# A change to a kernel

A Trainium2 kernel in Tile. Each change is traced through the code before it is run; then its result is given, and at the end why.

## The inputs

From the reference program:

~~~python
D_MODEL = 2048
BATCH = 1
SEQ = 256
DEPTH = 2
HEAD_DIM = 128
N_HEADS_TOTAL = D_MODEL // HEAD_DIM
N_FOX = N_HEADS_TOTAL // 2
N_DIFF = N_HEADS_TOTAL - N_FOX
FOX_WIDTH = N_FOX * HEAD_DIM
DIFF_WIDTH = N_DIFF * HEAD_DIM
MIX_WIDTH = FOX_WIDTH + DIFF_WIDTH
DIFF_QK_DIM = HEAD_DIM // 2
D_FF = 4 * D_MODEL
ROPE_THETA = 500000.0
ROT_DIM = DIFF_QK_DIM // 4
BLOCK_Q = 128
ALPHA = (2.0 * DEPTH) ** 0.25
BETA = (8.0 * DEPTH) ** -0.25
LN_EPS = 1e-5
RMS_EPS = 1e-5
ADA_SCALE = 0.5
_SIZES = [FOX_WIDTH, FOX_WIDTH, FOX_WIDTH, N_FOX, DIFF_WIDTH, DIFF_WIDTH, DIFF_WIDTH]
IN_COLS = sum(_SIZES)
_SPLITS = [int(v) for v in np.cumsum(_SIZES)[:-1]]
kernel_name = "hybrid_fox_diffattn_deepnorm_adaln"
_drawn_inputs = setup_inputs
def setup_inputs(seed: int = 0) -> dict:
    key = jax.random.key(seed)
    ks = jax.random.split(key, 20)
    f32 = jnp.float32
    x = jax.random.normal(ks[0], (BATCH, SEQ, D_MODEL), f32)
    c = jax.random.normal(ks[1], (BATCH, D_MODEL), f32)
    positions = jnp.broadcast_to(jnp.arange(SEQ, dtype=jnp.int32)[None, :], (BATCH, SEQ))
    w_ada = jax.random.normal(ks[2], (DEPTH, D_MODEL, 6 * D_MODEL), f32) * (ADA_SCALE * D_MODEL ** -0.5)
    b_ada = jax.random.normal(ks[3], (DEPTH, 6 * D_MODEL), f32) * 0.02
    col_scale = jnp.concatenate([
        jnp.ones((2 * FOX_WIDTH,), f32), jnp.full((FOX_WIDTH,), BETA, f32),
        jnp.ones((N_FOX + 2 * DIFF_WIDTH,), f32), jnp.full((DIFF_WIDTH,), BETA, f32)])
    w_in = jax.random.normal(ks[4], (DEPTH, D_MODEL, IN_COLS), f32) * (D_MODEL ** -0.5) * col_scale
    b_f = 2.0 + 0.5 * jax.random.normal(ks[5], (DEPTH, N_FOX), f32)
    lambda_q1 = jax.random.normal(ks[6], (DEPTH, DIFF_QK_DIM), f32) * 0.1
    lambda_k1 = jax.random.normal(ks[7], (DEPTH, DIFF_QK_DIM), f32) * 0.1
    lambda_q2 = jax.random.normal(ks[8], (DEPTH, DIFF_QK_DIM), f32) * 0.1
    lambda_k2 = jax.random.normal(ks[9], (DEPTH, DIFF_QK_DIM), f32) * 0.1
    subln_g = 1.0 + 0.02 * jax.random.normal(ks[10], (DEPTH, HEAD_DIM), f32)
    w_o = jax.random.normal(ks[11], (DEPTH, MIX_WIDTH, D_MODEL), f32) * (MIX_WIDTH ** -0.5) * BETA
    ln1_g = 1.0 + 0.02 * jax.random.normal(ks[12], (DEPTH, D_MODEL), f32)
    ln1_b = 0.02 * jax.random.normal(ks[13], (DEPTH, D_MODEL), f32)
    w_up = jax.random.normal(ks[14], (DEPTH, D_MODEL, D_FF), f32) * (D_MODEL ** -0.5)
    w_down = jax.random.normal(ks[15], (DEPTH, D_FF, D_MODEL), f32) * (D_FF ** -0.5) * BETA
    ln2_g = 1.0 + 0.02 * jax.random.normal(ks[16], (DEPTH, D_MODEL), f32)
    ln2_b = 0.02 * jax.random.normal(ks[17], (DEPTH, D_MODEL), f32)
    return {"x": x, "c": c, "positions": positions, "w_ada": w_ada, "b_ada": b_ada,
            "w_in": w_in, "b_f": b_f, "lambda_q1": lambda_q1, "lambda_k1": lambda_k1,
            "lambda_q2": lambda_q2, "lambda_k2": lambda_k2, "subln_g": subln_g,
            "w_o": w_o, "ln1_g": ln1_g, "ln1_b": ln1_b, "w_up": w_up, "w_down": w_down,
            "ln2_g": ln2_g, "ln2_b": ln2_b}
def setup_inputs(seed=0):
    import zlib
    import numpy as np
    out = dict(_drawn_inputs(seed))
    spreads = {}
    factors = {'b_f': 198.592,
     'lambda_q1': 39.584,
     'lambda_k1': 4.29,
     'lambda_q2': 7.972,
     'lambda_k2': 4.619,
     'subln_g': 8.0}
    for name, (base, spread) in spreads.items():
        noise = np.random.default_rng([zlib.crc32(name.encode()), seed]).standard_normal(out[name].shape)
        drawn = base * np.exp(spread * noise) if base else spread * noise
        out[name] = __import__('jax').numpy.asarray(drawn.astype(out[name].dtype))
    for name, factor in factors.items():
        out[name] = (out[name] * factor).astype(out[name].dtype)
    return out
~~~

## The kernel

This version passes the check below.

~~~python
import math
from contextlib import ExitStack
import numpy as np
import concourse.bass as bass
import concourse.tile as tile
from concourse import mybir
from concourse.masks import make_identity
from concourse._compat import with_exitstack
F32 = mybir.dt.float32
F32R = mybir.dt.float32r
I32 = mybir.dt.int32
AF = mybir.ActivationFunctionType
ALU = mybir.AluOpType
PSUM = bass.MemoryType.PSUM
P = 128
D = 2048
S = 256
NT = S // P
KT = D // P
DEPTH = 2
HD = 128
NF = 8
ND = 8
FW = NF * HD
DFF = 4 * D
GRP = 2048
ROT = 16
HALF = ROT // 2
THETA = 500000.0
ALPHA = (2.0 * DEPTH) ** 0.25
LN_EPS = 1e-5
RMS_EPS = 1e-5
BIG = 1e30
CW = 512
OFF_FQ, OFF_FK, OFF_FV = 0, FW, 2 * FW
OFF_FF = 3 * FW
OFF_DQ = OFF_FF + NF
OFF_DK = OFF_DQ + FW
OFF_DV = OFF_DK + FW
RAW_BUFS = 7
W_BUFS = 3
G_BUFS = 10
E1_BUFS = 8
E2_BUFS = 5
PASSES = [(0, 4), (4, 8), (8, 12), (12, 16)]
SKIP = 2
AHEAD = 10
TAIL = 12
OTAIL = 8
HOLD = 6
LEAD = 8
WAIT = ((50, 0), (40, 40))
GAP = 2
PREP = 3
STEP = ((2, 2), (2, 2))
RATES = ((0.8, 0.8, 1.0, 0.52, 1.2), (1.05, 0.83, 0.64, 0.17))
def lambda_init(layer):
    return 0.8 - 0.6 * math.exp(-0.3 * layer)
def short(v, bits):
    m, e = math.frexp(v)
    return math.ldexp(float(round(m * 2**bits)), e - bits)
@with_exitstack
def decoder(ctx: ExitStack, tc: tile.TileContext, x, c, positions, w_ada, b_ada, w_in, b_f,
            lambda_q1, lambda_k1, lambda_q2, lambda_k2, subln_g, w_o, ln1_g, ln1_b, w_up, w_down,
            ln2_g, ln2_b, out):
    nc = tc.nc
    const = ctx.enter_context(tc.tile_pool(name="const", bufs=1))
    big = ctx.enter_context(tc.tile_pool(name="big", bufs=1))
    wp = ctx.enter_context(tc.tile_pool(name="wp", bufs=1))
    gp = ctx.enter_context(tc.tile_pool(name="gp", bufs=1))
    sm = ctx.enter_context(tc.tile_pool(name="sm", bufs=2))
    psum = ctx.enter_context(tc.tile_pool(name="psum", bufs=4, space=PSUM))
    def bank():
        return psum.tile([P, 512], F32, tag="bank", name="bank", bufs=4)
    def mm():
        return psum.tile([P, 512], F32, tag="mm", name="mm", bufs=4)
    def g4(shape, name, dtype=F32):
        return gp.tile(shape, dtype, tag="g4", name=name, bufs=G_BUFS)
    def e1(shape, name, dtype=F32):
        return sm.tile(shape, dtype, tag="e1", name=name, bufs=E1_BUFS)
    def e2(shape, name):
        return sm.tile(shape, F32, tag="e2", name=name, bufs=E2_BUFS)
    crow = e1([KT, P], "crow")
    nc.sync.dma_start(crow, c.rearrange("b (a p) -> (b a) p", p=P))
    ident = const.tile([P, P], F32, name="ident")
    make_identity(nc, ident)
    pc = bank()
    nc.tensor.transpose(pc[:, 0:KT], crow, ident[0:KT, 0:KT])
    cact = const.tile([P, KT], F32, name="cact")
    nc.scalar.activation(cact, pc[:, 0:KT], AF.Silu)
    xacc = big.tile([P, NT, D], F32, name="xacc")
    ones = const.tile([P, P], F32, name="ones")
    nc.vector.memset(ones, 1.0)
    ones_r = const.tile([P, P], F32R, name="ones_r")
    nc.vector.tensor_copy(ones_r, ones)
    badaT = []
    for l in range(DEPTH):
        r1 = e1([96, P], "r1")
        nc.scalar.dma_start(r1, b_ada[l].rearrange("(a p) -> a p", p=P))
        pv = bank()
        nc.tensor.transpose(pv[:, 0:96], r1, ident[0:96, 0:96])
        bT = const.tile([P, 96], F32, name=f"badaT{l}")
        nc.vector.tensor_copy(bT, pv[:, 0:96])
        badaT.append(bT)
    def split_w(raw, a, b, into=None):
        if into is None:
            wh = wp.tile([P, a, b], F32R, tag="wh", name="wh", bufs=W_BUFS)
            wl = wp.tile([P, a, b], F32R, tag="wl", name="wl", bufs=W_BUFS)
        else:
            wh, wl = into
        nc.scalar.copy(wh, raw)
        nc.vector.tensor_sub(wl, raw, wh.bitcast(F32))
        return wh, wl
    def wload(src, a, b, into=None):
        raw = wp.tile([P, a, b], F32, tag="raw", name="raw", bufs=RAW_BUFS)
        nc.sync.dma_start(raw, src)
        return split_w(raw, a, b, into)
    def ada_add(acc, raw, kt, fresh):
        k = cact[:, kt:kt + 1]
        if fresh:
            nc.vector.tensor_scalar(acc, raw, k, None, ALU.mult)
        else:
            nc.vector.scalar_tensor_tensor(acc, raw, k, acc, ALU.mult, ALU.add)
    def ada_T(l, vec, kt0):
        acc = gp.tile([P, 2, CW], F32, tag="acc", name="acc", bufs=1)
        for kt in range(KT):
            raw = wp.tile([P, 2, CW], F32, tag="raw", name="rawa", bufs=RAW_BUFS)
            rows = w_ada[l, kt * P:(kt + 1) * P, :].rearrange("p (v n) -> p v n", n=D)
            nc.sync.dma_start(raw, rows[:, vec:vec + 2, kt0 * P:kt0 * P + CW])
            ada_add(acc, raw, kt, kt == 0)
            if kt < KT - 1:
                yield 1
        def finish():
            ps = bank()
            for f in range(8):
                nc.tensor.matmul(ps[:, f:f + 1], lhsT=acc[:, f // 4, (f % 4) * P:(f % 4 + 1) * P],
                                 rhs=ones[:, 0:1], start=True, stop=True)
            for i in range(2):
                s0 = (vec + i) * KT + kt0
                nc.vector.scalar_tensor_tensor(modT[l, vec + i][:, kt0:kt0 + 4], ps[:, 4 * i:4 * i + 4], float(i),
                                               badaT[l][:, s0:s0 + 4], ALU.add, ALU.add)
        pending[(l, vec, kt0)] = finish
        yield 1
    def ada_G(l, vec):
        gates[l, vec] = []
        for half in range(2):
            c0 = vec * D + half * 1024
            acc = gp.tile([P, 1024], F32, tag="acc", name="acc", bufs=1)
            nc.gpsimd.memset(acc, 0.0)
            nc.sync.dma_start(acc[0:1, :], b_ada[l:l + 1, c0:c0 + 1024])
            for kt in range(KT):
                raw = wp.tile([P, 1024], F32, tag="raw", name="rawa", bufs=RAW_BUFS)
                nc.sync.dma_start(raw, w_ada[l, kt * P:(kt + 1) * P, c0:c0 + 1024])
                ada_add(acc, raw, kt, False)
                if kt < KT - 1:
                    yield 1
            hi, lo = split_w(acc.unsqueeze(1), 1, 1024)
            g = g4([P, 1024], f"gate{l}_{vec}_{half}")
            gates[l, vec].append(g)
            def finish(g=g, hi=hi, lo=lo):
                for q in range(2):
                    qs = slice(q * CW, (q + 1) * CW)
                    ps = bank()
                    nc.tensor.matmul(ps, lhsT=ones_r, rhs=hi[:, 0, qs], start=True, stop=False)
                    nc.tensor.matmul(ps, lhsT=ones_r, rhs=lo[:, 0, qs], start=False, stop=True)
                    nc.scalar.activation(g[:, qs], ps, AF.Identity, bias=ones[:, 0:1])
            pending[(l, vec, "gate", half)] = finish
            yield 1
    modT = {}
    gates = {}
    ready = set()
    pending = {}
    side = []
    rate = [0.0, 0.0]
    later = []
    hold = [0]
    nop = lambda: None
    def want_mod(l, vec, kts=range(0, KT, 4)):
        for v in (vec, vec + 1):
            if (l, v) not in modT:
                modT[l, v] = const.tile([P, KT], F32, name=f"mod{l}_{v}")
        return [ada_T(l, vec, kt0) for kt0 in kts]
    def side_rate(per_block):
        rate[0] = per_block
    def settle(*keys):
        for k in keys or list(pending):
            if k in pending:
                pending.pop(k)()
                ready.add(k)
    def side_pop():
        settle()
        try:
            return next(side[0])
        except StopIteration:
            side.pop(0)
            return 0
    def side_step():
        rate[1] += rate[0]
        while rate[1] >= 1.0 and side:
            rate[1] -= side_pop()
        if not side:
            rate[1] = 0.0
    def side_flush():
        while side:
            side_pop()
        settle()
    def gate_part(key, half):
        side_until(key + ("gate", half))
        return gates[key][half]
    def side_until(*keys):
        while True:
            settle(*keys)
            if all(k in ready for k in keys):
                break
            side_pop()
    tasks = []
    count = [0]
    def spawn(gen, after=0):
        tasks.append([count[0] + after, gen])
    def run_tasks(now=None):
        for t in list(tasks):
            if t[0] <= count[0] or now:
                try:
                    t[0] = count[0] + next(t[1])
                except StopIteration:
                    tasks.remove(t)
    def finish_tasks():
        while tasks:
            run_tasks(True)
    def block(src, a, b, into=None):
        count[0] += 1
        run_tasks()
        settle()
        if hold[0] > 0:
            hold[0] -= 1
        else:
            side_step()
        if later:
            later.pop(0)()
        return wload(src, a, b, into)
    def mm3(o, hi, lo, wh, wl, start, stop):
        nc.tensor.matmul(o, lhsT=hi, rhs=wh, start=start, stop=False)
        nc.tensor.matmul(o, lhsT=hi, rhs=wl, start=False, stop=False)
        nc.tensor.matmul(o, lhsT=lo, rhs=wh, start=False, stop=stop)
    def proj(po, lhs, wrows, c0, kt0, kt1, first=True, last=True):
        for kb in range(kt0, kt1, 2):
            wh, wl = block(wrows(kb, 2, c0, CW), 2, CW)
            need_h(kb + AHEAD)
            for j in range(2):
                kt = kb + j
                for t in range(NT):
                    mm3(po[t], lhs(kt, 0, t), lhs(kt, 1, t), wh[:, j, :], wl[:, j, :],
                        first and kt == kt0, last and kt == kt1 - 1)
    def proj_tail(po, lhs, wrows, c0, kt0, kt1, done):
        room = big.tile([P, 4, 2, 2, CW], F32R, tag="hT", name="room")
        ws = []
        for i, kb in enumerate(range(kt0, kt1, 2)):
            ws.append(block(wrows(kb, 2, c0, CW), 2, CW, (room[:, i, 0], room[:, i, 1]) if i < 4 else None))
        for t in range(NT):
            for kt in range(kt0, kt1):
                wh, wl = ws[(kt - kt0) // 2]
                j = (kt - kt0) % 2
                mm3(po[t], lhs(kt, 0, t), lhs(kt, 1, t), wh[:, j, :], wl[:, j, :], False, kt == kt1 - 1)
            done(t)
    def rows_of(w):
        def f(kb, a, c0, n):
            return w[kb * P:(kb + a) * P, c0:c0 + n].rearrange("(a p) n -> p a n", p=P)
        return f
    mask = const.tile([P, 2, P], F32, name="mask")
    tri = const.tile([P, 2, P], F32, name="tri")
    sel = const.tile([4 * NF, NF], F32, name="sel")
    rowc = const.tile([4 * NF, 5], F32, name="rowc")
    mhalf = const.tile([P, 2], F32, name="mhalf")
    sinT = const.tile([P, NT, HALF], F32, name="sinT")
    cosT = const.tile([P, NT, HALF], F32, name="cosT")
    neglam, subg, bfb, lnT = [], [], [], []
    def constants():
        nc.gpsimd.memset(mhalf, -0.5)
        nc.gpsimd.memset(mask, 0.0)
        nc.gpsimd.affine_select(out=mask[:, 1, :], in_=mask[:, 1, :], compare_op=ALU.is_ge, fill=BIG,
                                base=0, pattern=[[-1, P]], channel_multiplier=1)
        nc.gpsimd.memset(tri, 1.0)
        nc.gpsimd.affine_select(out=tri[:, 0, :], in_=tri[:, 0, :], compare_op=ALU.is_ge, fill=0.0,
                                base=0, pattern=[[1, P]], channel_multiplier=-1)
        nc.gpsimd.memset(sel, 0.0)
        for i in range(4):
            nc.gpsimd.affine_select(out=sel, in_=sel, compare_op=ALU.not_equal, fill=1.0, base=-NF * i,
                                    pattern=[[-1, NF]], channel_multiplier=1)
        nc.gpsimd.memset(rowc, 1.0)
        for i in range(4):
            for base, sign in ((-NF * i, 1), (NF * (i + 1) - 1, -1)):
                nc.gpsimd.affine_select(out=rowc[:, i:i + 1], in_=rowc[:, i:i + 1], compare_op=ALU.is_ge,
                                        fill=0.0, base=base, pattern=[[0, 1]], channel_multiplier=sign)
        nc.gpsimd.affine_select(out=rowc[:, 4:5], in_=rowc[:, 4:5], compare_op=ALU.is_ge, fill=0.0,
                                base=-2 * NF, pattern=[[0, 1]], channel_multiplier=1)
        pos_i = const.tile([P, NT], I32, name="pos_i")
        nc.scalar.dma_start(pos_i, positions[0].rearrange("(t p) -> p t", p=P))
        pos_f = const.tile([P, NT], F32, name="pos_f")
        nc.vector.tensor_copy(pos_f, pos_i)
        inv_freq = np.float32(THETA) ** (-np.arange(0, ROT, 2, dtype=np.float32) / np.float32(ROT))
        shp = [P, NT, HALF]
        ang = const.tile(shp, F32, name="ang")
        for i in range(HALF):
            nc.vector.tensor_scalar(ang[:, :, i], pos_f, float(inv_freq[i]), None, ALU.mult)
        RND = 1.5 * 2.0**23
        turn = const.tile(shp, F32, name="turn")
        nc.vector.tensor_scalar(turn, ang, 1.0 / (2 * math.pi), None, ALU.mult)
        nc.vector.tensor_scalar(turn, turn, RND, None, ALU.add)
        nc.vector.tensor_scalar(turn, turn, -RND, None, ALU.add)
        th = const.tile(shp, F32, name="th")
        nc.vector.tensor_scalar(th, turn, RND * 2.0**11, None, ALU.add)
        nc.vector.tensor_scalar(th, th, -RND * 2.0**11, None, ALU.add)
        tl = const.tile(shp, F32, name="tl")
        nc.vector.tensor_sub(tl, turn, th)
        c1 = short(2 * math.pi, 11)
        c2 = short(2 * math.pi - c1, 11)
        c3 = 2 * math.pi - c1 - c2
        for part, coef in ((th, c1), (tl, c1), (th, c2), (tl, c2), (turn, c3)):
            nc.vector.scalar_tensor_tensor(ang, part, -coef, ang, ALU.mult, ALU.add)
        PI_IN = 3.1415925
        nc.vector.tensor_scalar(ang, ang, PI_IN, -PI_IN, ALU.min, ALU.max)
        nc.scalar.activation(sinT, ang, AF.Sin)
        nc.scalar.activation(cosT, ang, AF.Sin, scale=0.5)
        nc.vector.tensor_mul(cosT, cosT, cosT)
        nc.vector.tensor_scalar(cosT, cosT, -2.0, 1.0, ALU.mult, ALU.add)
        for l in range(DEPTH):
            dots = const.tile([P, 2], F32, name=f"dots{l}")
            for i, (a, b) in enumerate(((lambda_q1, lambda_k1), (lambda_q2, lambda_k2))):
                ta = e1([P, 64], "ta")
                tb = e1([P, 64], "tb")
                nc.scalar.dma_start(ta, a[l:l + 1, :].broadcast_to([P, 64]))
                nc.scalar.dma_start(tb, b[l:l + 1, :].broadcast_to([P, 64]))
                nc.vector.tensor_mul(ta, ta, tb)
                nc.vector.reduce_sum(dots[:, i:i + 1], ta, axis=mybir.AxisListType.X)
            ex = const.tile([P, 2], F32, name=f"ex{l}")
            nc.scalar.activation(ex, dots, AF.Exp)
            nl = const.tile([P, 1], F32, name=f"neglam{l}")
            nc.vector.tensor_sub(nl, ex[:, 1:2], ex[:, 0:1])
            nc.vector.tensor_scalar(nl, nl, -lambda_init(l), None, ALU.add)
            neglam.append(nl)
            sg = const.tile([P, 1], F32, name=f"subg{l}")
            nc.scalar.dma_start(sg, subln_g[l].rearrange("(p o) -> p o", o=1))
            nc.vector.tensor_scalar(sg, sg, 1.0 - lambda_init(l), None, ALU.mult)
            subg.append(sg)
            bf = const.tile([P, NF], F32, name=f"bf{l}")
            nc.scalar.dma_start(bf, b_f[l:l + 1, :].broadcast_to([P, NF]))
            bfb.append(bf)
            r2 = e1([64, P], "r2")
            for i, v in enumerate((ln1_g, ln1_b, ln2_g, ln2_b)):
                nc.scalar.dma_start(r2[i * KT:(i + 1) * KT], v[l].rearrange("(a p) -> a p", p=P))
            pv = bank()
            nc.tensor.transpose(pv[:, 0:64], r2, ident[0:64, 0:64])
            gT = const.tile([P, 64], F32, name=f"lnT{l}")
            nc.vector.tensor_copy(gT, pv[:, 0:64])
            lnT.append(gT)
    h_steps = [None, KT, KT]
    def need_h(upto):
        while h_steps[1] < min(upto, h_steps[2]):
            h_steps[1] = next(h_steps[0])
    def make_h(hT, A, B, kt0, kt1, coef=None):
        for k2 in range(kt0, kt1, 2):
            if coef is not None and k2 % 4 == 0:
                coef(k2)
            pt = bank().rearrange("p (a s) -> p a s", a=2)
            for j in range(2):
                for t in range(NT):
                    nc.tensor.transpose(pt[:, j, t * P:(t + 1) * P],
                                        xacc[:, t, (k2 + j) * P:(k2 + j + 1) * P], ident)
            h32 = e2([P, 2, S], "h32")
            for j in range(2):
                kt = k2 + j
                nc.scalar.activation(h32[:, j, :], pt[:, j, :], AF.Identity,
                                     bias=B[:, kt:kt + 1], scale=A[:, kt:kt + 1])
            nc.vector.tensor_copy(hT[:, k2:k2 + 2, 0, :], h32)
            nc.vector.tensor_sub(hT[:, k2:k2 + 2, 1, :], h32, hT[:, k2:k2 + 2, 0, :].bitcast(F32))
            yield k2 + 2
    def add_gated(po, key, ch, stats, last, tiles=range(NT)):
        g = gate_part(key, ch // 2)[:, (ch % 2) * CW:(ch % 2 + 1) * CW]
        cs = slice(ch * CW, (ch + 1) * CW)
        for t in tiles:
            tmp = e2([P, CW], "tmp")
            nc.vector.tensor_mul(tmp, po[t], g)
            nc.vector.tensor_add(xacc[:, t, cs], xacc[:, t, cs], tmp)
            if last:
                nc.vector.bn_stats(stats[:, t, ch, :], xacc[:, t, cs])
    def row_stats(stats, t):
        mv = sm.tile([P, 2], F32, tag="mv", name="mv")
        nc.vector.bn_aggr(mv, stats[:, t])
        ve = sm.tile([P, 1], F32, tag="ve", name="ve")
        nc.vector.tensor_scalar(ve, mv[:, 1:2], LN_EPS, None, ALU.add)
        rs = sm.tile([P, 1], F32, tag="rs", name="rs")
        nc.gpsimd.tensor_tensor(rs, ve, mhalf[:, 0:1], ALU.pow)
        return mv[:, 0:1], rs
    def normalize(t, q, mean, rs):
        xs = xacc[:, t, q * CW:(q + 1) * CW]
        nc.vector.tensor_scalar(xs, xs, mean, rs, ALU.subtract, ALU.mult)
    def norm_first(stats):
        ms = row_stats(stats, 0)
        for q in range(4):
            normalize(0, q, *ms)
    def norm_h(stats, A, B, coef, end=KT):
        ms = [None] + [row_stats(stats, t) for t in range(1, NT)]
        hT = big.tile([P, KT, 2, S], F32R, tag="hT", name="hT")
        def steps():
            for q in range(4):
                for t in range(1, NT):
                    normalize(t, q, *ms[t])
                yield from make_h(hT, A, B, q * 4, q * 4 + 4, coef)
        h_steps[:] = [steps(), 0, end]
        hold[0] = HOLD
        need_h(AHEAD)
        return hT
    def affine_later(g, b):
        def piece(ch):
            cs = slice(ch * CW, (ch + 1) * CW)
            gb = e2([P, CW], "gb")
            nc.sync.dma_start(gb, g[:, cs].broadcast_to([P, CW]))
            bb = e2([P, CW], "bb")
            nc.sync.dma_start(bb, b[:, cs].broadcast_to([P, CW]))
            for t in range(NT):
                xs = xacc[:, t, cs]
                nc.vector.scalar_tensor_tensor(xs, xs, ALPHA, gb, ALU.mult, ALU.mult)
                nc.vector.scalar_tensor_tensor(xs, bb, ALPHA, xs, ALU.mult, ALU.add)
        pieces = [lambda ch=ch: piece(ch) for ch in range(4)]
        return pieces
    def do_later(pieces, wait=4, every=2):
        later.extend([nop] * wait)
        for p in pieces:
            later.extend([p] + [nop] * every)
    def final_rows():
        res = []
        for ch in range(4):
            cs = slice(ch * CW, (ch + 1) * CW)
            gb = g4([P, 2, CW], "gbf")
            nc.sync.dma_start(gb[:, 0, :], ln2_g[DEPTH - 1:DEPTH, cs].broadcast_to([P, CW]))
            nc.sync.dma_start(gb[:, 1, :], ln2_b[DEPTH - 1:DEPTH, cs].broadcast_to([P, CW]))
            res.append(gb)
        return res
    def final(stats, t, gbs):
        mean, rs = row_stats(stats, t)
        for ch in range(4):
            cs = slice(ch * CW, (ch + 1) * CW)
            xs = xacc[:, t, cs]
            nc.vector.scalar_tensor_tensor(xs, xs, mean, gbs[ch][:, 0, :], ALU.subtract, ALU.mult)
            nc.vector.scalar_tensor_tensor(xs, xs, rs, gbs[ch][:, 1, :], ALU.mult, ALU.add)
            nc.sync.dma_start(out[0, t * P:(t + 1) * P, cs], xs)
    def split_out(dst, kt, src):
        nc.scalar.copy(dst[:, kt, 0, :], src)
        nc.vector.tensor_sub(dst[:, kt, 1, :], src, dst[:, kt, 0, :].bitcast(F32))
    def heads_T(raw, name):
        oT = g4([P, 4, S], name)
        for h2 in range(0, 4, 2):
            pt = bank().rearrange("p (a s) -> p a s", a=2)
            for j in range(2):
                for t in range(NT):
                    nc.tensor.transpose(pt[:, j, t * P:(t + 1) * P],
                                        raw[:, t, (h2 + j) * HD:(h2 + j + 1) * HD], ident)
            nc.scalar.copy(oT[:, h2:h2 + 2, :], pt)
        return oT
    def softmax_rows(ps, qt):
        nk = (qt + 1) * P
        m = mask[:, 1, :] if qt == 0 else mask.rearrange("p a k -> p (a k)")
        s = e1([P, S], "s")[:, 0:nk]
        mn = sm.tile([P, 1], F32, tag="mn", name="mn", bufs=4)
        nc.vector.tensor_tensor_reduce(s, ps, m, 1.0, 3.0e38, ALU.add, ALU.min, mn)
        su = sm.tile([P, 1], F32, tag="su", name="su", bufs=4)
        nc.scalar.activation(s, s, AF.Exp, bias=mn, scale=-1.0, accum_out=su)
        rs = sm.tile([P, 1], F32, tag="rs4", name="rs", bufs=4)
        nc.vector.reciprocal(rs, su)
        return s, rs
    def probs_T(p0, p1):
        pt = bank()
        nc.tensor.transpose(pt[:, 0:P], p0, ident)
        nc.tensor.transpose(pt[:, P:2 * P], p1[:, 0:P], ident)
        nc.tensor.transpose(pt[:, 2 * P:3 * P], p1[:, P:2 * P], ident)
        pT = sm.tile([P, 3 * P], F32, tag="pT", name="pT", bufs=2)
        nc.scalar.copy(pT, pt[:, 0:3 * P])
        return pT
    def fox_head(h, qT, kT, V, FL, FR, MX):
        j = h % 4
        ps = bank().rearrange("p (a s) -> p a s", a=2)
        pr = []
        for qt in range(NT):
            nk = (qt + 1) * P
            nc.tensor.matmul(ps[:, qt, 0:nk], lhsT=qT[:, j, qt * P:(qt + 1) * P], rhs=kT[:, j, 0:nk],
                             start=True, stop=False)
            nc.tensor.matmul(ps[:, qt, 0:nk], lhsT=FL[:, qt * P:(qt + 1) * P], rhs=FR[:, j, 0:nk],
                             start=False, stop=True)
        for qt in range(NT):
            p, rs = softmax_rows(ps[:, qt, 0:(qt + 1) * P], qt)
            nc.scalar.mul(p, p, rs)
            pr.append(p)
        yield GAP
        pT = probs_T(*pr)
        yield GAP
        po = bank()
        v = V[h // 4][:, :, (h % 4) * HD:(h % 4 + 1) * HD]
        nc.tensor.matmul(po[:, 0:S], lhsT=v[:, 0, :], rhs=pT[:, 0:S], start=True, stop=False)
        nc.tensor.matmul(po[:, P:S], lhsT=v[:, 1, :], rhs=pT[:, S:S + P], start=False, stop=True)
        split_out(MX, h, po[:, 0:S])
    def diff_head(l, h, qT, kT, V, MX):
        j = h % 4
        pss = [bank().rearrange("p (a s) -> p a s", a=2) for _ in range(2)]
        for qt in range(NT):
            nk = (qt + 1) * P
            for cc in range(2):
                rr = slice(cc * 64, cc * 64 + 64)
                nc.tensor.matmul(pss[cc][:, qt, 0:nk], lhsT=qT[rr, j, qt * P:(qt + 1) * P],
                                 rhs=kT[rr, j, 0:nk], start=True, stop=True)
        pr = []
        for qt in range(NT):
            nk = (qt + 1) * P
            p1, r1 = softmax_rows(pss[1][:, qt, 0:nk], qt)
            nc.vector.tensor_mul(r1, r1, neglam[l])
            nc.scalar.mul(p1, p1, r1)
            p0, r0 = softmax_rows(pss[0][:, qt, 0:nk], qt)
            nc.vector.scalar_tensor_tensor(p0, p0, r0, p1, ALU.mult, ALU.add)
            pr.append(p0)
        yield GAP
        pT = probs_T(*pr)
        yield GAP
        po = bank()
        v = V[h // 4][:, :, (h % 4) * HD:(h % 4 + 1) * HD]
        nc.tensor.matmul(po[:, 0:P], lhsT=pT[:, 0:P], rhs=v[:, 0, :], start=True, stop=True)
        nc.tensor.matmul(po[:, P:S], lhsT=pT[:, P:S], rhs=v[:, 0, :], start=True, stop=False)
        nc.tensor.matmul(po[:, P:S], lhsT=pT[:, S:S + P], rhs=v[:, 1, :], start=False, stop=True)
        ms = sm.tile([P, NT], F32, tag="ms", name="ms")
        o = e1([P, NT, HD], "o")
        for qt in range(NT):
            nc.scalar.activation(o[:, qt, :], po[:, qt * P:(qt + 1) * P], AF.Square, accum_out=ms[:, qt:qt + 1])
        nc.vector.tensor_scalar(ms, ms, 1.0 / HD, RMS_EPS, ALU.mult, ALU.add)
        ri = sm.tile([P, NT], F32, tag="ri", name="ri")
        nc.gpsimd.tensor_tensor(ri, ms, mhalf, ALU.pow)
        for qt in range(NT):
            nc.scalar.mul(o[:, qt, :], po[:, qt * P:(qt + 1) * P], ri[:, qt:qt + 1])
        yield GAP
        pt = bank()
        for qt in range(NT):
            nc.tensor.transpose(pt[:, qt * P:(qt + 1) * P], o[:, qt, :], ident)
        nc.scalar.mul(MX[:, h, 0, :], pt[:, 0:S], subg[l])
        nc.vector.scalar_tensor_tensor(MX[:, h, 1, :], pt[:, 0:S], subg[l], MX[:, h, 0, :].bitcast(F32),
                                       ALU.mult, ALU.subtract)
    def rope(raw):
        v = raw.rearrange("p t (c d) -> p t c d", d=64)
        x1, x2 = v[:, :, :, 0:HALF], v[:, :, :, HALF:ROT]
        cb = cosT.unsqueeze(2).broadcast_to([P, NT, 8, HALF])
        sb = sinT.unsqueeze(2).broadcast_to([P, NT, 8, HALF])
        t = [e1([P, NT, 8, HALF], f"rope{i}") for i in range(4)]
        nc.vector.tensor_mul(t[0], x1, cb)
        nc.vector.tensor_mul(t[1], x2, sb)
        nc.vector.tensor_mul(t[2], x2, cb)
        nc.vector.tensor_mul(t[3], x1, sb)
        nc.vector.tensor_sub(x1, t[0], t[1])
        nc.vector.tensor_add(x2, t[2], t[3])
    def forget(l, hT, res):
        raw = wp.tile([P, KT, NF], F32, tag="raw", name="fraw", bufs=RAW_BUFS)
        nc.sync.dma_start(raw, w_in[l, :, OFF_FF:OFF_FF + NF].rearrange("(a p) n -> p a n", p=P))
        wf = wp.tile([P, KT, 2 * NF], F32R, tag="wh", name="wf", bufs=W_BUFS)
        nc.scalar.copy(wf[:, :, 0:NF], raw)
        nc.vector.tensor_sub(wf[:, :, NF:2 * NF], raw, wf[:, :, 0:NF].bitcast(F32))
        pw = bank()
        for kt in range(KT):
            nc.tensor.matmul(pw[0:2 * NF], lhsT=wf[:, kt, :], rhs=hT[:, kt].rearrange("p a s -> p (a s)"),
                             start=kt == 0, stop=kt == KT - 1)
        zr = e2([2 * NF, 2, S], "zr")
        nc.scalar.copy(zr, pw[0:2 * NF].rearrange("p (a s) -> p a s", a=2))
        yield 1
        pf = bank()
        for t in range(NT):
            for a in range(2):
                nc.tensor.matmul(pf[:, t * NF:(t + 1) * NF], lhsT=zr[:, a, t * P:(t + 1) * P],
                                 rhs=sel[0:2 * NF, :], start=a == 0, stop=a == 1)
        shp = [P, NT, NF]
        z = sm.tile(shp, F32, tag="fz", name="z", bufs=1)
        nc.vector.tensor_add(z, pf[:, 0:NT * NF].rearrange("p (t n) -> p t n", t=NT),
                             bfb[l].unsqueeze(1).broadcast_to(shp))
        e = sm.tile(shp, F32, tag="fe", name="e", bufs=1)
        u = sm.tile(shp, F32, tag="fu", name="u", bufs=1)
        nc.vector.scalar_tensor_tensor(e, z, -1.0, z, ALU.mult, ALU.min)
        nc.scalar.activation(e, e, AF.Exp)
        nc.vector.tensor_scalar(u, e, 1.0, None, ALU.add)
        lf = sm.tile([P, NT, 4, NF], F32, tag="fl", name="lf", bufs=1)
        nc.scalar.activation(lf[:, :, 0, :], u, AF.Ln)
        nc.vector.tensor_scalar(u, u, -1.0, None, ALU.add)
        nc.vector.tensor_sub(e, e, u)
        nc.vector.tensor_add(e, e, lf[:, :, 0, :])
        nc.vector.tensor_scalar(z, z, 0.0, None, ALU.min)
        for i in range(4):
            nc.vector.tensor_sub(lf[:, :, i, :], z, e)
        R = 4 * NF
        yield 2
        pcum = bank()
        nc.tensor.matmul(pcum[0:R, 0:S], lhsT=lf[:, 0].rearrange("p a n -> p (a n)"),
                         rhs=tri.rearrange("p a k -> p (a k)"), start=True, stop=False)
        nc.tensor.matmul(pcum[0:R, P:S], lhsT=lf[:, 1].rearrange("p a n -> p (a n)"),
                         rhs=tri[:, 0, :], start=False, stop=True)
        fh = e1([R, S], "fh", F32R)
        nc.scalar.copy(fh, pcum[0:R, 0:S])
        fl = e1([R, S], "fl")
        nc.vector.tensor_sub(fl, pcum[0:R, 0:S], fh.bitcast(F32))
        tA = e1([R, S], "tA")
        nc.vector.tensor_scalar(tA, fh.bitcast(F32), rowc[:, 0:1], -1.0, ALU.mult, ALU.mult)
        tB = e1([R, S], "tB")
        nc.vector.tensor_scalar(tB, fl, rowc[:, 1:2], rowc[:, 4:5], ALU.mult, ALU.subtract)
        FL = sm.tile([R, S], F32R, tag="FL", name="FL", bufs=1)
        nc.vector.tensor_sub(FL, tA, tB)
        nc.vector.tensor_scalar(tA, fh.bitcast(F32), rowc[:, 2:3], rowc[:, 0:1], ALU.mult, ALU.add)
        nc.vector.tensor_scalar(tB, fl, rowc[:, 3:4], rowc[:, 1:2], ALU.mult, ALU.add)
        FG = sm.tile([R, S], F32, tag="FG", name="FG", bufs=1)
        nc.vector.tensor_add(FG, tA, tB)
        res.extend((FL, FG))
    def mixer(l, hT, gate_key, stats, passes, done):
        wr = rows_of(w_in[l])
        def lhs(kt, part, t):
            return hT[:, kt, part, t * P:(t + 1) * P]
        cols = ([(f"dv{i}", OFF_DV + i * CW, None) for i in range(2)]
                + [(f"d{n}{g}", o + g * CW, s) for g in range(2)
                   for n, o, s in (("q", OFF_DQ, -float(HD // 2) ** -0.5), ("k", OFF_DK, None))]
                + [(f"fv{i}", OFF_FV + i * CW, None) for i in range(2)]
                + [(f"f{n}{g}", o + g * CW, s) for g in range(2)
                   for n, o, s in (("q", OFF_FQ, -float(HD) ** -0.5), ("k", OFF_FK, None))])
        where = {name: (c0, s) for name, c0, s in cols}
        part = {}
        early = None
        if len(passes) > 1:
            early = big.tile([P, 4, NT, CW], F32, tag="hm", name="early", bufs=2)
        def slot(name):
            if early is not None and name in ("dq0", "dk0", "dq1", "dk1"):
                return early[:, ("dq0", "dk0", "dq1", "dk1").index(name)]
            return g4([P, NT, CW], name)
        def chunk(name, kt0=None, kt1=None, hold=False):
            if kt0 is None:
                kt0, kt1 = (passes[-1][0] if name in part or name in held else 0), KT
            c0, scale = where[name]
            fresh = name not in held
            po = [mm() for _ in range(NT)] if fresh else held.pop(name)
            proj(po, lhs, wr, c0, kt0, kt1, fresh, not hold)
            if hold:
                held[name] = po
                return None
            if name not in part:
                r = part[name] = slot(name)
                for t in range(NT):
                    if scale is None:
                        nc.scalar.copy(r[:, t, :], po[t])
                    else:
                        nc.scalar.mul(r[:, t, :], po[t], scale)
            else:
                r = part[name]
                for t in range(NT):
                    if scale is None:
                        nc.vector.tensor_add(r[:, t, :], po[t], r[:, t, :])
                    else:
                        nc.vector.scalar_tensor_tensor(r[:, t, :], po[t], scale, r[:, t, :], ALU.mult, ALU.add)
            return r
        held = {}
        names = [name for name, _, _ in cols[:len(cols) - SKIP]]
        for i, (kt0, kt1, before) in enumerate(passes):
            before()
            if i < len(passes) - 1:
                first = list(held)
                rest = [n for n in names if n not in held]
                tail = rest[-2:] if i < len(passes) - 2 else names[:2]
                for name in first + [n for n in rest if n not in tail] + tail:
                    chunk(name, kt0, kt1, name in tail)
        side_rate(RATES[l][0])
        V = [chunk(f"dv{i}") for i in range(2)]
        need_h(KT)
        fg = []
        spawn(forget(l, hT, fg))
        def prep(raw, rot, name, res):
            if rot:
                rope(raw)
            yield PREP
            res.append(heads_T(raw, name))
        def pair(kind, g, rot):
            qk = []
            for n in ("q", "k"):
                raw = chunk(f"{kind}{n}{g}")
                spawn(prep(raw, rot, f"{kind}{n}T", qk))
                run_tasks()
            return qk
        def diff_later(h, qk, V):
            yield from diff_head(l, h, *qk, V, MXd)
        def fox_later(h, qk, V, FR):
            yield from fox_head(h, *qk, V, fg[0], FR[0], MXf)
        def fr_later(g, res):
            FR = g4([4 * NF, 4, S], "FR", F32R)
            nc.vector.tensor_mul(FR, fg[1].unsqueeze(1).broadcast_to([4 * NF, 4, S]),
                                 sel[:, g * 4:g * 4 + 4].unsqueeze(2).broadcast_to([4 * NF, 4, S]))
            res.append(FR)
            yield 0
        MXd = MXf = None
        for g in range(2):
            qk = pair("d", g, True)
            if g == 0:
                MXd = big.tile([P, 8, 2, S], F32R, tag="hm", name="MXd", bufs=2)
            side_rate(RATES[l][1])
            for i in range(4):
                spawn(diff_later(g * 4 + i, qk, V), PREP + 1 + i * STEP[0][g])
        V = [chunk(f"fv{i}") for i in range(2)]
        for g in range(2):
            FR = []
            qk = pair("f", g, False)
            spawn(fr_later(g, FR))
            if g == 0:
                MXf = big.tile([P, 8, 2, S], F32R, tag="hm", name="MXf", bufs=2)
            for i in range(4):
                spawn(fox_later(g * 4 + i, qk, V, FR), PREP + 1 + i * STEP[1][g])
        def lhs_o(kt, part, t):
            return (MXf if kt < 8 else MXd)[:, kt % 8, part, t * P:(t + 1) * P]
        side_rate(RATES[l][2])
        wo = rows_of(w_o[l])
        def finish(ch, po, t):
            add_gated(po, gate_key, ch, stats, True, [t])
            done(t)
        for chs in ((0, 1), (2,), (3,)):
            pos = [[mm() for _ in range(NT)] for _ in chs]
            final_ch = chs == (3,)
            for kt0 in (8, 0):
                if kt0 == 0:
                    finish_tasks()
                for ch, po in zip(chs, pos):
                    end = kt0 + 8 - (OTAIL if final_ch and kt0 == 0 else 0)
                    proj(po, lhs_o, wo, ch * CW, kt0, end, kt0 == 8, kt0 == 0 and not final_ch)
            if final_ch:
                proj_tail(pos[0], lhs_o, wo, 3 * CW, 8 - OTAIL, 8, lambda t: finish(3, pos[0], t))
            else:
                for ch, po in zip(chs, pos):
                    add_gated(po, gate_key, ch, stats, True)
    def mlp(l, hT, gate_key, stats, done, halves, pieces):
        wu = rows_of(w_up[l])
        def up(c0, kt0, kt1):
            pu = [mm(), mm(), bank(), bank()]
            for kb in range(kt0, kt1, 2):
                wh, wl = block(wu(kb, 2, c0, CW), 2, CW)
                need_h(kb + AHEAD)
                for j in range(2):
                    kt = kb + j
                    for f in range(4):
                        cs = slice(f * P, (f + 1) * P)
                        nc.tensor.matmul(pu[f], lhsT=wh[:, j, cs], rhs=hT[:, kt].rearrange("p a s -> p (a s)"),
                                         start=kt == kt0, stop=False)
                        nc.tensor.matmul(pu[f][:, 0:S], lhsT=wl[:, j, cs], rhs=hT[:, kt, 0, :],
                                         start=False, stop=kt == kt1 - 1)
            return pu
        def up_narrow(c0, kt0, kt1):
            pu = [mm().rearrange("p (f s) -> p f s", f=2) for _ in range(2)]
            for kb in range(kt0, kt1, 2):
                wh, wl = block(wu(kb, 2, c0, CW), 2, CW)
                need_h(kb + AHEAD)
                for j in range(2):
                    kt = kb + j
                    for f in range(4):
                        cs = slice(f * P, (f + 1) * P)
                        o = pu[f // 2][:, f % 2, :]
                        nc.tensor.matmul(o, lhsT=wh[:, j, cs], rhs=hT[:, kt, 0, :],
                                         start=kt == kt0 and f % 2 == 0, stop=False)
                        nc.tensor.matmul(o, lhsT=wh[:, j, cs], rhs=hT[:, kt, 1, :], start=False, stop=False)
                        nc.tensor.matmul(o, lhsT=wl[:, j, cs], rhs=hT[:, kt, 0, :], start=False,
                                         stop=kt == kt1 - 1 and f % 2 == 1)
            return pu
        def up_out(pu, Hs, fs, part=None):
            for f2 in range(0, 4, 2):
                t2 = e2([P, 2, S], "t2")
                if part is None:
                    for i in range(2):
                        nc.scalar.copy(t2[:, i, :], pu[f2 + i][:, S:2 * S])
                        nc.vector.tensor_add(t2[:, i, :], pu[f2 + i][:, 0:S], t2[:, i, :])
                    nc.vector.scalar_tensor_tensor(t2, t2, 0.0, t2, ALU.max, ALU.mult)
                else:
                    nc.vector.tensor_add(t2, pu[f2 // 2], part[:, f2:f2 + 2, :])
                    nc.scalar.activation(t2, t2, AF.Relu)
                    nc.scalar.activation(t2, t2, AF.Square)
                H = Hs[fs // 2]
                f0 = (fs % 2) * 4 + f2
                nc.scalar.copy(H[:, f0:f0 + 2, 0, :], t2)
                nc.vector.tensor_sub(H[:, f0:f0 + 2, 1, :], t2, H[:, f0:f0 + 2, 0, :].bitcast(F32))
        ysum = []
        parts = {}
        NG = DFF // GRP
        for g in range(NG):
            Hs = [big.tile([P, 8, 2, S], F32R, tag="hm", name="Hs", bufs=2) for _ in range(2)]
            sets = range(GRP // CW)
            if g == 0 and halves is not None:
                for fs in range(LEAD):
                    part = g4([P, 4, S], "part")
                    for i, p in enumerate(up_narrow(fs * CW, 0, 8)):
                        nc.scalar.copy(part[:, 2 * i:2 * i + 2, :], p)
                    parts[fs] = part
                halves()
                side_rate(RATES[l][3])
                do_later(pieces, WAIT[1][0])
            elif g == 0:
                do_later(pieces, WAIT[1][1])
            if g == NG - 1:
                for ch in range(4):
                    for t in range(NT):
                        later.extend([nop, lambda ch=ch, t=t: add_gated(
                            {t: ysum[ch][:, t, :]}, gate_key, ch, stats, False, [t]), nop])
            for fs in sets:
                c0 = g * GRP + fs * CW
                early = parts.pop(c0 // CW, None)
                up_out(up(c0, 0, KT) if early is None else up_narrow(c0, 8, KT), Hs, fs, early)
            def lhs(kt, part, t):
                return Hs[kt // 8][:, kt % 8, part, t * P:(t + 1) * P]
            wd = rows_of(w_down[l, g * GRP:(g + 1) * GRP, :])
            last = g == NG - 1
            for ch in range(4):
                po = [mm() for _ in range(NT)]
                tail = last and ch == 3
                proj(po, lhs, wd, ch * CW, 0, KT - TAIL if tail else KT, True, not tail)
                if tail:
                    def finish(t):
                        add_gated(po, gate_key, ch, stats, True, [t])
                        done(t)
                    proj_tail(po, lhs, wd, ch * CW, KT - TAIL, KT, finish)
                elif last:
                    add_gated(po, gate_key, ch, stats, True)
                elif g == 0:
                    y = g4([P, NT, CW], "ysum")
                    for t in range(NT):
                        nc.scalar.copy(y[:, t, :], po[t])
                    ysum.append(y)
                else:
                    for t in range(NT):
                        nc.vector.tensor_add(ysum[ch][:, t, :], po[t], ysum[ch][:, t, :])
    def coeffs(l, vec, ln):
        ll, i = ln
        g, b = lnT[ll][:, i * KT:(i + 1) * KT], lnT[ll][:, (i + 1) * KT:(i + 2) * KT]
        A = sm.tile([P, KT], F32, tag="A", name="A")
        B = sm.tile([P, KT], F32, tag="B", name="B")
        def coef(k0):
            side_until((l, vec, k0))
            ks = slice(k0, k0 + 4)
            nc.vector.tensor_mul(A[:, ks], g[:, ks], modT[l, vec + 1][:, ks])
            nc.vector.tensor_mul(B[:, ks], b[:, ks], modT[l, vec + 1][:, ks])
            nc.vector.tensor_add(B[:, ks], B[:, ks], modT[l, vec][:, ks])
        return A, B, coef
    def new_stats():
        return sm.tile([P, NT, 4, 6], F32, tag="stats", name="stats")
    hT = big.tile([P, KT, 2, S], F32R, tag="hT", name="hT")
    def x_rows(a, b):
        for t in range(NT):
            nc.sync.dma_start(xacc[:, t, a * P:b * P], x[0, t * P:(t + 1) * P, a * P:b * P])
        yield (b - a) / 4
    def alpha_x(t, a, b):
        nc.scalar.mul(xacc[:, t, a * P:b * P], xacc[:, t, a * P:b * P], ALPHA)
    def first_pass(i):
        a, b = PASSES[i]
        if i == 0:
            side.extend([x_rows(a, b)] + want_mod(0, 0, [a]))
            side_pop()
            constants()
        side_flush()
        h_steps[:] = [make_h(hT, modT[0, 1], modT[0, 0], a, b), a, b]
        need_h(a + AHEAD)
        for t in range(NT):
            later.extend([nop, nop, nop, nop, lambda t=t: alpha_x(t, a, b)])
        if i + 1 < len(PASSES):
            n = PASSES[i + 1]
            side.extend([x_rows(*n)] + want_mod(0, 0, [n[0]]))
            side_rate(4.5 * (n[1] - n[0]) / ((12 - SKIP) * (b - a) / 2))
        else:
            side.append(ada_G(0, 2))
            side.extend(want_mod(0, 3))
    for l in range(DEPTH):
        stats = new_stats()
        if l == 0:
            passes = [(a, b, lambda i=i: first_pass(i)) for i, (a, b) in enumerate(PASSES)]
        else:
            side.extend(want_mod(l, 3))
            hT = norm_h(old, *coeffs(l, 0, (l - 1, 2)))
            do_later(affine_later(ln2_g[l - 1:l], ln2_b[l - 1:l]), WAIT[0][0])
            passes = [(0, KT, nop)]
        mixer(l, hT, (l, 2), stats, passes, lambda t: norm_first(stats) if t == 0 else None)
        early_up = l == 0
        hT = norm_h(stats, *coeffs(l, 3, (l, 0)), 8 if early_up else KT)
        def halves():
            h_steps[2] = KT
            need_h(8 + AHEAD)
        old = new_stats()
        if l + 1 < DEPTH:
            side.extend([ada_G(l, 5)] + want_mod(l + 1, 0) + [ada_G(l + 1, 2)])
            after = lambda t: norm_first(old) if t == 0 else None
        else:
            side.append(ada_G(l, 5))
            rows = []
            def after(t):
                if t == 0:
                    rows.extend(final_rows())
                final(old, t, rows)
        side_rate(RATES[l][4 if early_up else 3])
        mlp(l, hT, (l, 5), old, after, halves if early_up else None, affine_later(ln1_g[l:l + 1], ln1_b[l:l + 1]))
_INS = ["x", "c", "positions", "w_ada", "b_ada", "w_in", "b_f", "lambda_q1", "lambda_k1", "lambda_q2",
        "lambda_k2", "subln_g", "w_o", "ln1_g", "ln1_b", "w_up", "w_down", "ln2_g", "ln2_b"]
def kernel(**inputs):
    import concourse.bacc as bacc
    from concourse.bass_utils import run_bass_kernel_spmd
    nc = bacc.Bacc("TRN2", target_bir_lowering=False, num_devices=1)
    arrays, args = {}, []
    for name in _INS:
        a = np.ascontiguousarray(inputs[name])
        arrays[f"in_{name}_dram"] = a
        args.append(nc.dram_tensor(f"in_{name}_dram", a.shape, mybir.dt.from_np(a.dtype),
                                   kind="ExternalInput").ap())
    args.append(nc.dram_tensor("out_0_dram", (1, S, D), F32, kind="ExternalOutput").ap())
    with tile.TileContext(nc) as tc:
        decoder(tc, *args)
    r = run_bass_kernel_spmd(nc, [arrays], core_ids=[0])
    return r.results[0]["out_0_dram"]
~~~

## The check

Each version is built for the chip and then run in the instruction-level simulator with its race detector on. The run must end, and the outputs must be finite and agree with the reference within bounds. A version can fail by a data race, a semaphore race, a deadlock, NaN or inf, wrong values, a read of memory that it has not written, or a refusal by the build. The simulator fills memory that was never written with NaN and refuses most reads of bytes that still belong to an earlier tile. Tile gives a tile its slot at its first write; tiles of one tag take their slots in the order in which the code first writes them, while other ready work may be reordered; a deadlock over slots is found when the kernel is built. The race detector takes semaphore waits and drains, with what follows from them, as order. Queue order serves between TensorE's matmuls and transposes, except in the row-tile case below; on another engine it does not order a compute instruction's write after an earlier compute instruction's read, whatever the distance. It also counts as data races, when nothing orders them, two engines on one PSUM bank and 32-partition quadrant, reads included; two matmuls from different row tiles of one tiling mode into one bank and quadrant; and two Pool instructions in which different Q7 cores both read or both write the same 16 partitions, the cores being counted from each operand's start partition. A wait on an engine's compute instruction covers its earlier compute instructions. Most reads of SBUF or PSUM bytes last written under another tensor's name are refused, padding included.

## Change 1, to the kernel above

~~~diff
--- before.py
+++ after.py
@@ -48,6 +48,7 @@
 TAIL = 12
 OTAIL = 8
 HOLD = 6
+FIRST = 1.0
 LEAD = 8
 WAIT = ((50, 0), (40, 40))
 GAP = 2
@@ -182,6 +183,8 @@
         return [ada_T(l, vec, kt0) for kt0 in kts]
     def side_rate(per_block):
         rate[0] = per_block
+    def there(key):
+        return key in ready or key in pending
     def settle(*keys):
         for k in keys or list(pending):
             if k in pending:
@@ -245,7 +248,7 @@
     def proj(po, lhs, wrows, c0, kt0, kt1, first=True, last=True):
         for kb in range(kt0, kt1, 2):
             wh, wl = block(wrows(kb, 2, c0, CW), 2, CW)
-            need_h(kb + AHEAD)
+            need_h(kb + AHEAD, kb + 2)
             for j in range(2):
                 kt = kb + j
                 for t in range(NT):
@@ -353,9 +356,11 @@
             gT = const.tile([P, 64], F32, name=f"lnT{l}")
             nc.vector.tensor_copy(gT, pv[:, 0:64])
             lnT.append(gT)
-    h_steps = [None, KT, KT]
-    def need_h(upto):
+    h_steps = [None, KT, KT, None]
+    def need_h(upto, must=0):
         while h_steps[1] < min(upto, h_steps[2]):
+            if h_steps[1] >= must and h_steps[1] % 4 == 0 and not there(h_steps[3] + (h_steps[1],)):
+                break
             h_steps[1] = next(h_steps[0])
     def make_h(hT, A, B, kt0, kt1, coef=None):
         for k2 in range(kt0, kt1, 2):
@@ -398,7 +403,7 @@
         ms = row_stats(stats, 0)
         for q in range(4):
             normalize(0, q, *ms)
-    def norm_h(stats, A, B, coef, end=KT):
+    def norm_h(stats, A, B, coef, key, end=KT):
         ms = [None] + [row_stats(stats, t) for t in range(1, NT)]
         hT = big.tile([P, KT, 2, S], F32R, tag="hT", name="hT")
         def steps():
@@ -406,9 +411,9 @@
                 for t in range(1, NT):
                     normalize(t, q, *ms[t])
                 yield from make_h(hT, A, B, q * 4, q * 4 + 4, coef)
-        h_steps[:] = [steps(), 0, end]
+        h_steps[:] = [steps(), 0, end, key]
         hold[0] = HOLD
-        need_h(AHEAD)
+        need_h(AHEAD, 2)
         return hT
     def affine_later(g, b):
         def piece(ch):
@@ -665,7 +670,7 @@
                     chunk(name, kt0, kt1, name in tail)
         side_rate(RATES[l][0])
         V = [chunk(f"dv{i}") for i in range(2)]
-        need_h(KT)
+        need_h(KT, KT)
         fg = []
         spawn(forget(l, hT, fg))
         def prep(raw, rot, name, res):
@@ -734,7 +739,7 @@
             pu = [mm(), mm(), bank(), bank()]
             for kb in range(kt0, kt1, 2):
                 wh, wl = block(wu(kb, 2, c0, CW), 2, CW)
-                need_h(kb + AHEAD)
+                need_h(kb + AHEAD, kb + 2)
                 for j in range(2):
                     kt = kb + j
                     for f in range(4):
@@ -748,7 +753,7 @@
             pu = [mm().rearrange("p (f s) -> p f s", f=2) for _ in range(2)]
             for kb in range(kt0, kt1, 2):
                 wh, wl = block(wu(kb, 2, c0, CW), 2, CW)
-                need_h(kb + AHEAD)
+                need_h(kb + AHEAD, kb + 2)
                 for j in range(2):
                     kt = kb + j
                     for f in range(4):
@@ -836,7 +841,7 @@
             nc.vector.tensor_mul(A[:, ks], g[:, ks], modT[l, vec + 1][:, ks])
             nc.vector.tensor_mul(B[:, ks], b[:, ks], modT[l, vec + 1][:, ks])
             nc.vector.tensor_add(B[:, ks], B[:, ks], modT[l, vec][:, ks])
-        return A, B, coef
+        return A, B, coef, (l, vec)
     def new_stats():
         return sm.tile([P, NT, 4, 6], F32, tag="stats", name="stats")
     hT = big.tile([P, KT, 2, S], F32R, tag="hT", name="hT")
@@ -846,24 +851,25 @@
         yield (b - a) / 4
     def alpha_x(t, a, b):
         nc.scalar.mul(xacc[:, t, a * P:b * P], xacc[:, t, a * P:b * P], ALPHA)
+    def first_steps():
+        for a, b in PASSES:
+            for upto in make_h(hT, modT[0, 1], modT[0, 0], a, b, lambda kt: side_until((0, 0, kt))):
+                if upto == b:
+                    for t in range(NT):
+                        later.extend([nop, nop, lambda t=t: alpha_x(t, a, b)])
+                yield upto
     def first_pass(i):
         a, b = PASSES[i]
         if i == 0:
-            side.extend([x_rows(a, b)] + want_mod(0, 0, [a]))
+            for r in PASSES:
+                side.extend([x_rows(*r)] + want_mod(0, 0, range(*r, 4)))
+            side.append(ada_G(0, 2))
+            side.extend(want_mod(0, 3))
             side_pop()
             constants()
-        side_flush()
-        h_steps[:] = [make_h(hT, modT[0, 1], modT[0, 0], a, b), a, b]
-        need_h(a + AHEAD)
-        for t in range(NT):
-            later.extend([nop, nop, nop, nop, lambda t=t: alpha_x(t, a, b)])
-        if i + 1 < len(PASSES):
-            n = PASSES[i + 1]
-            side.extend([x_rows(*n)] + want_mod(0, 0, [n[0]]))
-            side_rate(4.5 * (n[1] - n[0]) / ((12 - SKIP) * (b - a) / 2))
-        else:
-            side.append(ada_G(0, 2))
-            side.extend(want_mod(0, 3))
+            h_steps[:] = [first_steps(), 0, KT, (0, 0)]
+            side_rate(FIRST)
+        need_h(a + AHEAD, a + 2)
     for l in range(DEPTH):
         stats = new_stats()
         if l == 0:
@@ -878,7 +884,7 @@
         hT = norm_h(stats, *coeffs(l, 3, (l, 0)), 8 if early_up else KT)
         def halves():
             h_steps[2] = KT
-            need_h(8 + AHEAD)
+            need_h(8 + AHEAD, 10)
         old = new_stats()
         if l + 1 < DEPTH:
             side.extend([ada_G(l, 5)] + want_mod(l + 1, 0) + [ada_G(l + 1, 2)])
~~~

### Trace

1. The hunks, in the diff's order.
- `FIRST = 1.0`: a new side rate, in yields per block.
- `there(key)`: reads `ready` and `pending` only.
- `proj`: passes `must = kb + 2` to `need_h`.
- `need_h`: `h_steps` gains a key, and the loop may break at multiples of 4.
- `norm_h`: takes the key, stores it, and calls `need_h(AHEAD, 2)`.
- `mixer`: `need_h(KT, KT)`. `up` and `up_narrow`: `must = kb + 2`.
- `coeffs`: returns `(l, vec)` as a fourth item.
- `first_steps`/`first_pass`: one generator over all PASSES, no `side_flush`. All of layer 0's x loads and `ada_T`, then `ada_G(0, 2)` and `want_mod(0, 3)`, are queued at the start. Touches xacc, hT, modT and, among others, tags acc, raw, wh, wl, bank, e2 and g4.
- `halves`: `need_h(8 + AHEAD, 10)`.

2. Arguments. `norm_h(old, *coeffs(l, 0, (l - 1, 2)))` now spreads A, B, coef and key onto `norm_h(stats, A, B, coef, key, end=KT)`. The other call adds `8 if early_up else KT`, which lands on `end`. The key `(0, 0) + (4,)` matches the `(l, vec, kt0)` that `ada_T` stores. The initial `None` key is never read, because `h_steps[1]` starts at KT. This closes.

3. Can a matmul read hT columns that are not yet written? At block kb, `must` is kb + 2, so the break is blocked until `h_steps[1] >= kb + 2`. The consumed columns kb and kb + 1 are therefore made. `need_h(KT, KT)` forces all 16 before `forget`, and `halves` forces 10 while later calls force kb + 2. This closes.

4. Is the late-bound `a, b` in `lambda t=t: alpha_x(t, a, b)` wrong? The lambda reads the generator's current range when popped, so the generator must not advance within six blocks. Start: `side_pop` issues x_rows(0,4), and `need_h(10, 2)` pops the 16 yields of ada_T(0). Steps 2 and 4 follow, then a break, as key (0,0,4) is absent. At rate 1.0, block 1 gives x_rows(4,8) and blocks 2 to 17 give ada_T(4). The two alpha calls run at blocks 3 and 6, with a, b still (0,4).
Next, block 17 makes steps 6 and 8, and the alphas run at blocks 20 and 23. Key 8 appears at block 34 (x_rows at 18, ada_T at 19 to 34). `first_pass(1)`, after block 20, has `must` 6 against 8 and breaks. Block 34 makes 10 and 12, with alphas at 37 and 40. Key 12 appears at block 51 (35, then 36 to 51), and the last alphas run at 54 and 57 with (12,16). The binding is fragile, but it holds on this schedule.

5. The single `acc` slot: each `finish` is called by `settle` in `block`, `side_pop` or `side_until` before the next accumulator's first write. `gp` tag acc therefore stays serial. This closes.

6. `ada_G(0, 2)` now starts earlier; what does that do to tag g4, with `G_BUFS = 10`? Block numbers first: `names` has 10 chunks of two blocks, and chunks run in passes 0 to 2 only, since `if i < len(passes) - 1` excludes the last. That is blocks 1 to 60. Then dv0 takes 61-62, dv1 63-64, dq0 65-66, dk0 67-68, dq1 69-70, dk1 71-72, fv0 73-74, fv1 75-76.

`ada_G` half 0 needs 16 yields. Blocks 52 to 60 give 9 at rate 1.0. `side_rate(RATES[l][0])` then sets 0.8, and blocks 62, 63, 64, 65, 67, 68, 69 give the other 7. The gate is pending at block 69, and `settle()` in block 70 runs `finish`, which writes `g4([P, 1024], ...)`.

In the old code `side.append(ada_G(0, 2))` ran after the flush in `first_pass(3)`, so its 16th yield came at about block 80 and the gate's write at about 81.

7. Live g4 tiles by code position. Entering block 65, six are held: dv0, dv1, fv0, fv1, fq0, fk0 (dq and dk live in `early`). All six are read later: dv by stage 3 of the eight diff heads, the others in the fox part.
- Prep dq0 is spawned at 66 and yields PREP = 3, so `heads_T` writes qT0 at block 69: 7 tiles.
- gate half 0 at block 70: 8.
- kT0 at block 71: 9.
- qT1 (dq1 ready at 70) at block 73: 10.
- kT1 (dk1 ready at 72) at block 75: 11.

With ten slots, kT1's first write needs an earlier tile released. The gate is read only in `add_gated`, so only qT0 or kT0 can go.

8. When are qT0 and kT0 last read? First-group heads are spawned at count 68 with delay `PREP + 1 + 2i`, so their stage 1 runs at blocks 72, 74, 76, 78. Head 3, at block 78, reads both tiles. Without the early gate there would be 10 tiles at block 75 and no wait, which agrees with the passing constant.

9. Could the scheduler run head 3 ahead of kT1's write and free the slot? Ready work may be reordered, so this needs a test. Second-group heads are spawned at count 72 and start at blocks 76, 78, 80, 82. Head 4 at block 76 calls `bank()` twice, and the first write of each is `nc.tensor.matmul(pss[cc][:, qt, 0:nk], lhsT=qT[...], rhs=kT[...])`, which reads kT1. Head 3 at block 78 also takes its `pss` from tag "bank". Tiles of one tag are first written in code order, so head 3's banks come after head 4's.

The cycle: kT1's copy waits for qT0 or kT0; both wait for head 3's matmuls; head 3's bank write comes after head 4's bank write; head 4's matmul waits for kT1. Nothing outside the ring releases a g4 slot: dv waits for stage 3 of the second-group heads, which also need kT1, and fv, fq0 and fk0 are read by fox work coded later still, through the same bank tag.

10. Float check on step 6: 0.8 accumulates to 1.0000000000000002 at block 65, so the pop there happens. If it slipped by one block, the gate would still be written by about block 71, well before 75. The count of 11 stands.

11. Remaining places. Gate half 1 arrives at about block 90 and plays no part in the first jam. The later layer's `norm_h` breaks only delay h steps that `must` then forces. New operands are the same instruction kinds as before, so engine and memory legality is not affected, and no tile is added that grows a pool.

12. Weighing. The lambda binding (step 4) survives, and hT reads are covered by `must`. The early queueing of `ada_G(0, 2)` places a gate tile in g4 before kT1, an eleventh live tile among ten slots, and the bank order closes a ring. It is fixed by code order and met while the build assigns slots, before any simulation. The forecast is a slot deadlock found by the build.

Verdict before the run: it deadlocks (chance of passing: 7 in 100).

### Result

The version deadlocked.

~~~text
DeadlockException: Deadlock detected!
Tile dkT_2349 (needed by I-2355, InstTensorCopy from kernel.py::463) is waiting for a slot of tag 'g4' of pool 'gp' (bufs=10); all of that tag's slots are held by dkT_2138, dqT_2053, dqT_2244, dv0_367, dv1_415, fk0_905, fq0_859, fv0_647, fv1_694, gate0_2_0_2073.
Tile wh_3505 (needed by I-3507, InstTensorCopy from kernel.py::112) is waiting for a slot of tag 'wh' (without tag= or offset=, a tile's tag is its name) of pool 'wp' (bufs=3); all of that tag's slots are held by wh_3202, wh_3450, wh_3471.
Tile rawa_3775 (needed by I-3776, InstDMACopy from kernel.py::130) is waiting for a slot of tag 'raw' of pool 'wp' (bufs=7); all of that tag's slots are held by raw_3503, raw_3545, raw_3566, raw_3614, raw_3635, raw_3688, raw_3757.
If the tiles on a line above must be live at the same time, raise bufs= for their tag or give some of them another tag.
  line 914, in kernel: with tile.TileContext(nc) as tc:
~~~

## Trying a fix

Steps 6 to 9 found this ring: gate0_2_0_2073 is the early gate, dkT_2349 the eleventh g4 tile against bufs=10, and the other nine names are step 7's. The gate needs its old place after kT1, so its queueing returns to the last pass.

~~~diff
--- before.py
+++ after.py
@@ -864,6 +864,4 @@
             for r in PASSES:
                 side.extend([x_rows(*r)] + want_mod(0, 0, range(*r, 4)))
-            side.append(ada_G(0, 2))
-            side.extend(want_mod(0, 3))
             side_pop()
             constants()
@@ -871,4 +869,7 @@
             side_rate(FIRST)
         need_h(a + AHEAD, a + 2)
+        if i == len(PASSES) - 1:
+            side.append(ada_G(0, 2))
+            side.extend(want_mod(0, 3))
     for l in range(DEPTH):
         stats = new_stats()
~~~

Queued after block 60, the gate's sixteen yields at 0.8 end near block 80, so it is written near 81 and ten g4 tiles stand at block 75, as in the passing kernel. The x loads and layer 0's first `ada_T` streams stay queued from the start, and no pool grows. A second ring hidden in the lazier `norm_h` steps is the remaining risk; their `must` order makes it small. Chance of passing: 88 in 100.

The patched version passed the check.

The run confirms that queueing the gate in the last pass ends this deadlock, and that no second one follows; it was not run on a chip. The patch cures the fault. It gives up the gate's and `want_mod(0, 3)`'s early start, so blocks 52 to 60 have no side work. `lambda t=t: alpha_x(t, a, b)` still binds `a, b` late and would be safer with `a=a, b=b`.

## Why change 1 failed

Tiles of one tag are first written in the order in which the code writes them, so a long-lived tile written early keeps its slot from those after it; a ring forms when the reader that would free a slot has to come after one that needs the waiting tile. The bank link of step 9 is likely: the message does not name it. Before the change the queueing in the last pass kept the gate's write after head 3, at about block 81.

On a chip. The build stops while the instructions are being ordered, so no program exists and nothing reaches a chip.

The trace in hindsight. Steps 6 to 9 decided it, and the message bears out the count of step 7. The recount of steps 4 and 6 agrees: alphas at blocks 3 to 57, the gate's yield at 69 and its write at 70.

Step 9 is false at "dv waits for stage 3 of the second-group heads": by `V[h // 4]`, dv0 serves heads 0 to 3 and only dv1 serves heads 4 to 7. dv0 still stays held, because head 3 is among its readers.

The late binding of step 4 stands unchanged in the patched version, which passed.

To carry over. When background work is queued earlier, recount the live tiles of each shared tag at the new position of its writes, in code order. Check whether anything, such as the first-write order of another shared tag, holds the reader that frees a slot behind a reader of the waiting tile.
